# A change to a kernel

A Trainium2 kernel in raw Bass. Each change is traced through the code before it is run; then its result is given, and at the end why.

## The inputs

From the reference program:

~~~python
D_MODEL = 1024
BATCH = 1
SEQ = 512
DEPTH = 2
GRID_W = 64
CTX_LEN = 256
N_MIXERS = 3
CHUNK = 64
CONV_K = 3
Q_BLOCK = 128
ROPE_BASE = 10000.0
EPS = 1e-6
ADA_CHUNKS = 6
GDN_HEADS = 8
GDN_HEAD_K = 128
GDN_HEAD_V = 128
GDN_KW = GDN_HEADS * GDN_HEAD_K
GDN_VW = GDN_HEADS * GDN_HEAD_V
GDN_IN = 2 * GDN_KW + 2 * GDN_VW + 4 * GDN_HEADS
SSD_INNER = 2 * D_MODEL
SSD_HEAD_DIM = 64
SSD_HEADS = SSD_INNER // SSD_HEAD_DIM
SSD_GROUPS = 8
SSD_STATE = 128
SSD_GN = SSD_GROUPS * SSD_STATE
SSD_CONV_CH = SSD_INNER + 2 * SSD_GN
SSD_IN = SSD_INNER + SSD_CONV_CH + 2 * SSD_HEADS
MLA_HEADS = 16
MLA_NOPE = 64
MLA_ROPE = 32
MLA_V = 64
MLA_Q_RANK = 768
MLA_KV_RANK = 256
MLA_IN = MLA_Q_RANK + MLA_KV_RANK + MLA_ROPE
N_EXPERTS = 16
EXPERT_FF = 1024
EC_CAPACITY = 2
F32 = jnp.float32
DEPTH_2 = 1
SSM_WIDTH = D_MODEL // 2
SSM_GROUP = 16
SSM_GROUPS = SSM_WIDTH // SSM_GROUP
SSM_STATE = 64
DT_MIN = 1e-3
DT_MAX = 1e-1
CONV_CH = D_MODEL // 2
HEAD_DIM = 64
N_KV_HEADS = 2
def setup_inputs(seed=0):
    out = dict(first_inputs(seed))
    for name, value in second_inputs(seed + 1).items():
        if name != "x":
            out[name + "_2"] = value
    return out
def setup_inputs(seed=0):
    import zlib
    import numpy as np
    out = dict(_drawn_inputs(seed))
    spreads = {}
    factors = {'norm2_g': 2.678,
     'gdn_norm_g': 3.623,
     'ssd_conv_b': 4.507,
     'ssd_d': 3.591,
     'ssd_norm_g': 2.787,
     'mix_norm_g_2': 2.871,
     'ssm_lam_re_2': 200.0,
     'q_norm_g_2': 25.196,
     'k_norm_g_2': 29.177,
     'cmp_pe_2': 12.184,
     'ffn_norm_g_2': 12.97,
     'ssm_lam_im_2': 38.728,
     'ssm_b_re_2': 52.136,
     'ssm_b_im_2': 51.456,
     'ssm_c_re_2': 52.352,
     'ssm_c_im_2': 51.784,
     'ssm_log_dt_2': 41.296}
    for name, (base, spread) in spreads.items():
        noise = np.random.default_rng([zlib.crc32(name.encode()), seed]).standard_normal(out[name].shape)
        drawn = base * np.exp(spread * noise) if base else spread * noise
        out[name] = jnp.asarray(drawn.astype(out[name].dtype))
    for name, factor in factors.items():
        out[name] = (out[name] * factor).astype(out[name].dtype)
    return out
~~~

## The kernel

This version passes the check below. Parts that the changes do not touch are left out, as marked.

~~~python
from contextlib import ExitStack
import numpy as np
import concourse.bass as bass
from concourse import mybir
F32 = mybir.dt.float32
F32R = mybir.dt.float32r
ALU = mybir.AluOpType
ACT = mybir.ActivationFunctionType
AX = mybir.AxisListType
P = 128
D = 1024
KD = D // P
CTX, SEQ = 256, 512
# ... lines 14 to 38 left out
NCMP, CMPB = SEQ // 32, 32
WU, WCB, WCC, WCX, WQ = 0, 512, 1024, 1536, 2048
WKC, WVC, WKS, WVS, WKW, WVW, WNG, WMG = 2560, 2688, 2816, 2944, 3072, 3200, 3328, 3352
NST = 16
TURN = 6.2831850
GP_PRE, GP_CONV, GP_ACT, R_IN, GO = 48, 24, 48, 24, 8
HALF = dict(ssd=12, ssd_z=12 + 2 * SG, conv=20 + 2 * SG, mix=22 + 2 * SG, ffn=26 + 2 * SG)
JOBS = SEQ // P * NH * 2
# ... lines 47 to 52 stand in the diff
CHUNK = KD * CW
RING = 6
NARROW = 3
NEG = -1e30
# ... lines 57 to 84 left out
def weight_plan():
# ... lines 86 to 114 left out
    for part, pairs in enumerate(FF_PARTS):
# ... lines 116 to 122 left out
USED = {item: n + 1 for n, item in enumerate(PLAN)}
# ... lines 124 to 149 left out
    def do(self, ins, sem=None):
        sem = sem or self.steps
        self.count[sem.name] = self.count.get(sem.name, 0) + 1
        self.last = (sem, self.count[sem.name])
        ins.then_inc(sem, 1)
    def settle(self):
        self.eng.wait_ge(*self.last)
class Signals:
    def __init__(self, new):
# ... lines 159 to 161 left out
        self.vec_steps = new("vec_steps")
        self.act_steps = new("act_steps")
        self.pool_steps = new("pool_steps")
        self.w_used = new("w_used")
# ... lines 166 to 289 left out
        self.s5_b = new("s5_b")
        self.s5_w = new("s5_w")
        self.s5_x = new("s5_x")
        self.s5_y = new("s5_y")
        self.s5_yd = new("s5_yd")
        self.s5_gelu = new("s5_gelu")
        self.s5_u = new("s5_u")
        self.cv_cc = new("cv_cc")
        self.cv_out = new("cv_out")
# ... lines 299 to 305 left out
class States:
    def __init__(self, new):
        self.zr, self.zi = new(), new()
        self.wr, self.wi = new(), new()
        self.xr, self.xi = new(), new()
# ... lines 311 to 313 left out
def build(nc, A):
    with ExitStack() as stack:
        s = Signals(lambda name: stack.enter_context(nc.semaphore(name)))
        w_ready = s.w_ready
        with nc.sbuf_tensor("arena", [P, ARENA], F32) as arena:
            pass
        top = [0]
# ... lines 321 to 327 left out
        def carve(*shape):
            n = int(np.prod(shape))
            a = arena[:, top[0]:top[0] + n]
# ... lines 331 to 337 left out
        ps = stack.enter_context(nc.psum_tensor("ps", [P, 8, 512], F32))
        RT = carve(KD, N)
# ... lines 340 to 368 left out
        S = [carve(HG, P) for _ in range(2)]
# ... lines 370 to 393 left out
        tenth = [RT.rearrange("p a b -> p (a b)")[:, x * HG * P:(x + 1) * HG * P].rearrange("p (a b) -> p a b", a=HG) for x in range(12)]
        rX, rA = tenth[0:6], tenth[6:12]
        top[0] = gend - 4 * NT * 16
# ... lines 397 to 400 left out
        top[0] = g1
# ... lines 402 to 407 left out
        top[0] = arow_at
        arow = carve(2, 2 * CW)
        top[0] = gend
        arow_gdn = carve(2 * CW)
        top[0] = base
# ... lines 413 to 436 left out
        def rounded(name, *shape):
            top[0] += -top[0] % 8
            n = int(np.prod(shape))
# ... lines 440 to 445 left out
        top[0] = ARENA - N - EB * CAPX - 2 * NE - 4 * 8
# ... lines 447 to 453 left out
        top[0] = base + KD * NE * SLOTS
# ... lines 455 to 462 left out
        top[0] = base
# ... lines 464 to 467 left out
        ng = carve(4, 3 * NH)
        kcm = carve(NCMP)
        vcm = carve(P)
        hidc = carve(2, 4, NCMP)
# ... lines 472 to 477 stand in the diff
        asum = carve(96)
        anm = carve(96)
        mixed = carve(KD, SEQ)
        PTb = [mixed[:, 2 * x:2 * x + 2, :].rearrange("p a b -> p (a b)").rearrange("p (k x q) -> p k x q", x=2, q=P) for x in range(2)]
# ... lines 482 to 486 left out
        uT = carve(4, SEQ)
        yg = uT
        ycv = carve(4, SEQ)
        Pb = [(uT, ycv)[x // 2][:, 2 * (x % 2):2 * (x % 2) + 2, :] for x in range(4)]
        Ec, Es = carve(4, SEQ), carve(4, SEQ)
        Bbd = carve(2, 4, P)
        Cbd = carve(2, NST, 32)
        braw, craw = carve(2, 4, 64), carve(2, NST, 16)
        parb, parc = gs1[:, 0, 0, 0:2], gs1[:, 0, 0, 2:4]
        sk, ck, fk, fr = carve(9, NST), carve(9, NST), carve(9, NST), carve(9, NST)
        dt5, r5, f5, nr5, ni5, kr5, ki5, t5, den5 = (carve(NST) for _ in range(9))
# ... lines 498 to 503 stand in the diff
        mact = [kC, vC]
        mt1, mt2 = braw.rearrange("p a b c -> p (a b c)"), craw.rearrange("p a b c -> p (a b c)")
        top[0] = base + KD * N + 6 * N
# ... lines 507 to 515 left out
        f = arena[:, leading_at + 4 * CHUNK:leading_at + 6 * CHUNK].rearrange("p (a b) -> p a b", a=8)
# ... lines 517 to 519 left out
        top[0] = base + KD * N
# ... lines 521 to 536 left out
        s_tmp = arena[:, top[0]:top[0] + NT * 2 * SH].rearrange("p (t h) -> p t h", t=NT)
# ... lines 538 to 557 left out
        top[0] = g0
# ... lines 559 to 642 left out
        def lead(t, half):
            if half == 0:
                return [(0, 4, h_lead[0][:, :, t, :])]
            return [(0, KD - 5, h_lead[1][:, :, t, :]), (KD - 5, 1, h_lead_last[:, :, t, :])]
        def slot_view(slot, shape):
            n = int(np.prod(shape))
# ... lines 649 to 686 left out
        def row_parts(l, e):
            j = e % EB
            x = [(0, slice(CAPX * (j % 2), CAPX * (j % 2) + CAPX), slice(CAPX * h, CAPX * h + CAPX), slice(512 * h, 512 * h + 512)) for h in range(2)]
            c = [(1, slice(CAPC * j, CAPC * j + CAPC), slice(CAPC * q, CAPC * q + CAPC), slice(CW * q, CW * q + CW)) for q in range(4)]
            return x + (c if l == 0 else [])
        LAST_GATE = (2, 0)
        HIDDEN = [(slice(0, 512), 0, 1), (slice(512, 512 + CW), 2, 3)]
# ... lines 694 to 713 left out
        def _(sp):
# ... lines 715 to 728 left out
            def low_blocks(hg):
                for p in range(PAIRS):
# ... lines 731 to 741 left out
                    for u in range(2):
                        for j in range(HG):
                            for x, name in enumerate(("low_u", "low_t")):
# ... lines 745 to 754 left out
            for item in PLAN:
                if item == ADA[2][0]:
                    sp.wait_ge(s.const_in, 16)
                    sp.dma_start(RT, A["tokens"]).then_inc(s.const_in, 16)
                for hg in range(GH // HG):
                    if item == FIRST_OUT[hg]:
                        low_blocks(hg)
                    if item == RECUR_AT[hg]:
                        sp.wait_ge(s.r_o, 2 * PAIRS * (hg + 1))
                        sp.dma_start(RT, A["spill"] if hg else A["tokens"]).then_inc(s.rt_back, 16)
                if item == SPILL_AT:
                    sp.wait_ge(s.resid, 16)
                    sp.dma_start(A["spill"], RT).then_inc(s.spilled, 16)
# ... lines 768 to 774 left out
                if item == ("sx", 0):
                    sp.wait_ge(s.sc_free, 32)
                    sp.dma_start(A["spill"][:, :, CTX:N], RT[:, :, CTX:N]).then_inc(s.spilled, 16)
                if item == BACK_AT:
                    sp.wait_ge(s.w_used, USED[("sz", SI // CW - 1)])
                    sp.dma_start(RT[:, :, CTX:N], A["spill"][:, :, CTX:N]).then_inc(s.rt_back, 16)
            for m in range(KD):
                sp.wait_ge(s.resid, RES_SSD + KD * len(FF_PARTS) + m + 1)
                sp.dma_start(A["out"][m], RT[:, m, CTX:N]).then_inc(s.out_done, 16)
            sp.wait_ge(s.out_done, 16 * KD)
        @block.gpsimd
        def _(pool):
# ... lines 787 to 803 left out
            for d in range(2):
                for x, l in enumerate(LEVELS):
# ... lines 806 to 814 left out
            def low_inverse(n):
                block = lambda x, rows_: x[rows_, :].rearrange("p (r c) -> p r c", c=LOW)
                both, second = slice(0, 64), slice(32, 64)
# ... lines 818 to 847 left out
            def rest_tokens(l):
                tiles = list(range(XT0 if l else 0, NT))
                for i, (t, half) in enumerate([(t, half) for t in tiles for half in range(2)]):
                    pool.wait_ge(s.ht_lead, 12 * l + i + 1)
                    for first, count, high in lead(t, half):
                        at = (4 * half + first) * P
                        g.do(pool.tensor_tensor(h_lo[t][:, at:at + count * P].rearrange("p (m c) -> p m c", c=P),
# ... lines 855 to 877 left out
            def tables(b):
                if b >= 2:
                    pool.wait_ge(s.s5_x, 2 * b - 2)
# ... lines 881 to 900 left out
        def _(pe):
# ... lines 902 to 1211 left out
            def route(l):
# ... lines 1213 to 1224 left out
                def turn(i):
                    t, half = tiles[i // 2], i % 2
# ... lines 1227 to 1279 left out
            def experts(l):
# ... lines 1281 to 1350 left out
                def scatter(q):
                    pe.wait_ge(s.e_spot, SPOTS[l] * (q + 1) - 1 + SPOTS[0] * EB * l)
                    pe.wait_ge(s.e_ylo, NE * l + EB * (q + 1))
                    for m in range(KD):
                        if m >= 2:
                            pe.wait_ge(s.sc_free, acc + KD * q + m - 1)
                        for b in range(2):
                            for half, y in enumerate((Yxhi, Yxlo)):
                                mm = pe.matmul(ps[:, 6 + m % 2, :], y[:, b, m * P:(m + 1) * P], spot_x[:, b, :],
                                               start=(b == 0 and half == 0), stop=(b == 1 and half == 1))
                        if l == 0:
                            for half, y in enumerate((Ychi, Yclo)):
                                mm = pe.matmul(ps[:, 4 + m % 2, 0:CTX], y[:, m * P:(m + 1) * P], spot_c, start=(half == 0), stop=(half == 1))
# ... lines 1364 to 1392 left out
            def ssd_scalars():
                pe.wait_ge(s.tl_step, 2)
                for t in range(NT):
                    for d in range(2):
                        o = slice(64 * t + 32 * d, 64 * t + 32 * d + 32)
# ... lines 1398 to 1400 left out
                for st in range(4):
                    for d in range(2):
                        for half in range(2):
                            q = 64 * d + 32 * half
# ... lines 1405 to 1423 left out
            def ssd_tile(g, i, part):
# ... lines 1425 to 1438 left out
                if part == 0 or i < 3:
                    mm = split_product(ps[:, 4 + 2 * (i % 2) + part, 0:nn], item, state.w, slice(m * P, (m + 1) * P), slice(c0, c0 + nn), g == i == part == 0)
                    if part == (1 if i < 3 else 0):
                        mm.then_inc(s.w_used if i % 2 else s.half_done, 1)
            def ssd_tokens(g):
# ... lines 1444 to 1448 left out
                for t in range(NT):
                    if t >= 4:
                        pe.wait_ge(s.str_out, NT * g + t - 3)
                    c = slice(t * P, (t + 1) * P)
# ... lines 1453 to 1457 left out
            def ssd_scores(g, st):
# ... lines 1459 to 1461 left out
                for d in range(2):
                    cx = slice((CHUNK_OF[d][st] - XT0) * P, (CHUNK_OF[d][st] - XT0 + 1) * P)
# ... lines 1464 to 1525 left out
            def product(out, w, cols_, x, tiles, before=None):
                (wh, wl), (xh, xl) = w, x
                for k in range(tiles):
                    if before:
                        before(k)
                    for n, (a, b) in enumerate(((wh, xh), (wh, xl), (wl, xh))):
# ... lines 1532 to 1534 left out
            def ssd_out():
# ... lines 1536 to 1541 left out
                for i in range(16):
# ... lines 1543 to 1547 left out
                    mm = split_product(ps[:, i % 4, :], item, w, slice((i % 2) * P, (i % 2 + 1) * P), slice(CTX, N))
# ... lines 1549 to 1553 left out
                for m in range(KD):
# ... lines 1555 to 1558 left out
                    product(ps[:, m % 2, :], w, slice(0, P), (y_hi, y_lo), SI // P, split_ready).then_inc(s.w_used, 1)
# ... lines 1560 to 1572 left out
            def project2(w, banks, n=P):
                for i, bank in enumerate(banks):
# ... lines 1575 to 1632 left out
            def attention():
# ... lines 1634 to 1636 left out
                kv = lambda h: slice(HD * (h // 4), HD * (h // 4) + HD)
                for u in range(4 * NH):
                    qt, h = u // NH, u % NH // 2 + 4 * (u % 2)
                    at = NCMP * (4 * qt + h % 4)
                    mm = pe.matmul(ps[:, (7, 4)[h // 4], at:at + NCMP], qT[kv(h), h % 4, qt * P:(qt + 1) * P], kcm[kv(h), :], start=True, stop=True)
                mm.then_inc(s.ao_mm, 1)
                pe.matmul(ps[:, 6, 0:P], cRep, vcm[0:NCMP, :], start=True, stop=True).then_inc(s.ao_mm, 1)
                def scores(n):
# ... lines 1645 to 1647 left out
                    for x in range(2):
                        r = slice(HD * x, HD * x + HD)
                        mm = pe.matmul(ps[:, 2 * (n % 2) + x, 0:nk], qT[r, j, qt * P:(qt + 1) * P], (kS, kW)[b][r, 0:nk], start=True, stop=True)
                    mm.then_inc(s.at_s, 1)
                def turned(n):
                    pe.wait_ge(s.at_o, n + 1)
                    for c, blocks_ in turns_of(n):
                        if c >= 2:
                            pe.wait_ge(s.at_c, c - 1)
                        for y, kb in enumerate(blocks_):
# ... lines 1658 to 1667 left out
                def values(n):
# ... lines 1669 to 1671 left out
                    for c, blocks_ in turns_of(n):
                        pe.wait_ge(s.at_c, c + 1)
                        for kb in blocks_:
                            for x in range(2):
                                r = slice(HD * x, HD * x + HD)
# ... lines 1677 to 1688 left out
                        turned(n - 2)
                    if n >= 3:
                        values(n - 3)
            def s5_input():
# ... lines 1693 to 1716 stand in the diff
                if x == 2 and i >= 1:
                    pe.wait_ge(s.cv_cc, i)
                for k in range(KD):
                    mm = pe.matmul(ps[:, (3 * i + x) % 5, :], w[:, k, (i % 2) * P:(i % 2 + 1) * P], h2[:, k, :], start=(k == 0), stop=(k == KD - 1))
                return mm
            def mix_tile(m, x):
                if m == 0:
                    pe.wait_ge(*((s.cv_out, 3), (s.cv_out, 3), (s.cv_cc, 4), (s.cv_out, 4))[x])
                elif x == 1:
                    pe.wait_ge(s.mg_mix, m)
                bank = (12 + 4 * m + x) % 5
                if x < 2:
                    project2(take(("mg", 1 + x, m)), [bank]).then_inc(s.w_used, 1)
                else:
                    w, src = take((("cvo", "nso")[x - 2], m)), (ycv, oA)[x - 2]
# ... lines 1732 to 1734 left out
            def branches():
                for u in range(UNITS):
# ... lines 1737 to 1740 left out
                        n = 3
                    else:
                        tile = lambda x: mix_tile(u - 4, x)
                        n = 4
# ... lines 1745 to 1752 stand in the diff
                        if u % 2:
# ... lines 1754 to 1769 stand in the diff
                            mm = pe.matmul(ps[:, b + 1 + x, :], w[:, 4 * x + k, :], yg[:, k, :], start=(k == 0), stop=(k == 3))
                    mm.then_inc(s.w_used, 1)
                pe.wait_ge(s.mg_mix, 2 * KD)
# ... lines 1773 to 1781 left out
            def ffn():
                for part, pairs in enumerate(FF_PARTS):
                    for n in pairs:
                        w = take_halves(("fg", n)), take_halves(("fu", n))
                        for x in range(2):
# ... lines 1787 to 1789 left out
                            for b in range(2):
# ... lines 1791 to 1794 left out
                                mm = product(ps[:, 2 * (i % 2) + b, :], w[b], slice(x * P, (x + 1) * P), (h2_hi, h2_lo), KD, split_ready)
# ... lines 1796 to 1800 left out
                    for m in range(KD):
# ... lines 1802 to 1804 left out
                        product(ps[:, 4 + m % 2, :], take_halves(("fd", part, m)), slice(0, P), (f_hi, f_lo), 2 * len(pairs)).then_inc(s.w_used, 1)
# ... lines 1806 to 1821 left out
        def _(act):
            a = Lane(act, s.act_steps)
            def norm(call, sets, layer=None, which=None):
                for k in range(KD):
# ... lines 1826 to 1828 left out
                    a.do(act.activation(nsqb[k % 4][:, c0:c1], RT[:, k, c0:c1], ACT.Square), s.nsq)
                act.wait_ge(s.nsq_sum, KD * call + KD)
                for j, (c0, nn, _) in enumerate(sets):
# ... lines 1832 to 1838 left out
                for k in range(KD):
                    for j, (c0, nn, v) in enumerate(sets):
# ... lines 1841 to 1853 left out
            def ada_row(b):
# ... lines 1855 to 1859 left out
                a.do(act.activation(ada_row_of(b), ps[:, ada_banks(b)[0], :], ACT.Copy), s.ada_row)
# ... lines 1861 to 1865 left out
            a.do(act.activation(tail[:, CTX:N], ps[0:4 * GH, 4, :], ACT.Copy))
            a.do(act.activation(tail[:, 0:CTX], ps[0:4 * GH, 5, 0:CTX], ACT.Copy), s.tl_in)
# ... lines 1868 to 1875 left out
            def gdn_scalars():
# ... lines 1877 to 1879 left out
                a.do(act.activation(rows0[:, 0:512], ps[:, 4, :], ACT.Copy), s.tl_rows)
                a.do(act.activation(rows0[:, 512:768], ps[:, 5, 0:256], ACT.Copy), s.tl_rows)
            def project(hg):
                for i in range(14):
                    if i < 12:
# ... lines 1885 to 1891 left out
                        a.do(act.activation(p[:, 1 + CTX + 1:1 + CTX + 1 + SEQ], ps[:, 2 * (i % 2), :], ACT.Copy), s.gp_pre)
                        a.do(act.activation(p[:, 1:1 + CTX], ps[:, 2 * (i % 2) + 1, 0:CTX], ACT.Copy), s.gp_pre)
# ... lines 1894 to 1915 left out
            def recurrence(hg):
# ... lines 1917 to 1920 left out
                halves_ = lambda u: (slice(64 * u, 64 * u + 64), slice(64 - 64 * u, 128 - 64 * u))
# ... lines 1922 to 1933 left out
                for p in range(PAIRS):
# ... lines 1935 to 1938 left out
                    for u in units:
                        one, two = halves_(u)
                        act.wait_ge(s.r_y, 2 * (3 * n + 2) + u + 1)
                        a.do(act.activation(rY[u][two, :, one], ps[two, own(p, u), 0:64 * HG].rearrange("p (j c) -> p j c", j=HG), ACT.Copy), s.r_u)
                    for u in units:
                        one, two = halves_(u)
                        act.wait_ge(s.r_tu, 2 * (3 * n + 2) + u + 1)
                        a.do(act.activation(rU[2 * (p % 2) + u][one, :, two], ps[one, own(p, u) + 1, 0:64 * HG].rearrange("p (j c) -> p j c", j=HG),
                                            ACT.Copy, scale=-1.0), s.r_u)
                    for u in units:
                        act.wait_ge(s.r_w, 2 * n + u + 1)
                        a.do(act.activation(flat(rX[2 * (p % 3) + u]), ps[:, own(p, u), :], ACT.Copy, scale=-1.0), s.r_nw)
# ... lines 1951 to 1953 left out
                    for u in units:
                        act.wait_ge(s.r_vn, 2 * n + u + 1)
                        a.do(act.activation(flat(vB[u]), ps[:, own(p, u) + 1, :], ACT.Copy), s.r_vnc)
            def gdn_out(hg):
                act.wait_ge(s.r_state, 12 * hg + 12)
                for j in range(HG):
# ... lines 1960 to 1966 left out
                    for b, (c0, nn, _) in enumerate((XSET, CSET)):
# ... lines 1968 to 1974 left out
                    for b, (c0, nn, _) in enumerate((XSET, CSET)):
# ... lines 1976 to 1983 left out
            def route(l):
                tiles = list(range(XT0 if l else 0, NT))
                act.wait_ge(s.lg_mm, 2 * l + 1)
                for c0, nn, vec in MSETS[l]:
                    a.do(act.activation(rk[0:NE, c0:c0 + nn], ps[0:NE, (2, 4)[vec], 0:nn], ACT.Copy), s.sm_exp if vec or l else None)
# ... lines 1989 to 1992 left out
                for i, (t, half) in enumerate([(t, half) for t in tiles for half in range(2)]):
# ... lines 1994 to 1996 left out
                    a.do(act.activation(turned_h[:, i % 8, :], ps[:, 6 + i % 2, :], ACT.Copy))
                    for first, count, high in lead(t, half):
                        a.do(act.activation(high, ps[:, 6 + i % 2, first * P:(first + count) * P].rearrange("p (m c) -> p m c", c=P), ACT.Copy),
# ... lines 2000 to 2004 left out
                for m in range(KD):
                    for b in ((2, 0, 1) if l == 0 else (0, 1)):
                        act.wait_ge(s.ga_mm, i + 1)
                        bank = ps[:, (i - (0, 24)[l]) % 4, :]
                        if b < 2:
                            a.do(act.activation(xs[:, m, 8 * b:8 * b + 8, 0:CAPX], bank.rearrange("p (e c) -> p e c", c=CAPX), ACT.Copy), s.ga_copied)
                        else:
                            a.do(act.activation(xs[:, m, :, CAPX:ns], bank.rearrange("p (e c) -> p e c", c=CAPC), ACT.Copy), s.ga_copied)
                        i += 1
            def experts(l):
# ... lines 2015 to 2020 left out
                def turned_hidden(e):
                    act.wait_ge(s.e_turn, NE * l + e + 1)
                    for x, (to, rows_) in enumerate(turned_views(l)):
                        a.do(act.activation(to, rows_, ACT.Copy), s.e_ht if x == len(MSETS[l]) - 1 else None)
                def lead_rows(e):
# ... lines 2026 to 2028 left out
                    for which, to, at, c in row_parts(l, e):
                        high = (Yxhi[to, e % EB // 2, c], Ychi[to, c])[which]
                        a.do(act.activation(high, ps[at, 4 + which, 0:c.stop - c.start], ACT.Copy), s.e_yhi if c.stop == D and which == len(MSETS[l]) - 1 else None)
# ... lines 2032 to 2043 left out
            def ssd_scalars():
# ... lines 2045 to 2055 left out
                a.do(act.activation(s_rows0, ps[:, 1, :], ACT.Copy), s.tl_rows)
            def chunk_lead(item):
# ... lines 2058 to 2061 left out
                a.do(act.activation(high, slot_view(place(item), shape_of(item)), ACT.Copy), s.w_lead)
            def ssd_copy(g, i):
# ... lines 2064 to 2070 left out
                a.do(act.activation(p[:, CTX + 2:N + 2], ps[:, b, :], ACT.Copy), s.gp_pre)
                if i < 3:
                    a.do(act.activation(p[:, 1:CTX + 1], ps[:, b + 1, 0:CTX], ACT.Copy), s.gp_pre)
# ... lines 2074 to 2082 left out
            def ssd_tokens(g):
                if g in ADA_SSD:
                    ada_row(ADA_SSD[g])
                for t in range(NT):
                    act.wait_ge(s.str_mm, NT * g + t + 1)
                    a.do(act.activation(s_xtok[g % 2][:, t, :], ps[:, 4 + t % 4, 0:2 * P], ACT.Copy))
                    a.do(act.activation(s_Btok[g % 2][:, t, :], ps[:, 4 + t % 4, 2 * P:3 * P], ACT.Copy), s.str_out)
# ... lines 2090 to 2125 left out
            def ssd_out():
                for n in range(2):
                    chunk_lead(("sz", n))
                for i in range(17):
# ... lines 2130 to 2139 left out
                    if i >= 1:
# ... lines 2141 to 2145 left out
                        a.do(act.activation(yT[:, j, :], yT[:, j, :], ACT.Copy, scale=col("snorm", j)), s.sz_n)
# ... lines 2147 to 2159 left out
            def values():
                for n in range(3):
                    act.wait_ge(s.w_used, USED[("bv", n)])
                    if n < 2:
                        a.do(act.activation(vS[:, n, :, :].rearrange("p a b -> p (a b)"), ps[:, n, :], ACT.Copy), s.bv_out)
                    else:
                        a.do(act.activation(ng.rearrange("p a b -> p (a b)"), ps[:, n, 0:4 * 3 * NH], ACT.Sigmoid), s.bv_out)
            def queries_keys():
# ... lines 2168 to 2178 left out
                for i in range(4):
                    a.do(act.activation(dst[i], ps[:, i, :], ACT.Copy), s.bq_copy)
# ... lines 2181 to 2183 left out
                for n in range(4):
                    act.wait_ge(s.w_used, USED[("bk", n)])
                    if n < 2:
                        a.do(act.activation(dst[4 + n], ps[:, 4 + n, :], ACT.Copy), s.bq_copy)
                    else:
                        tokens = ps[:, 4 + n, :].rearrange("p (n two) -> p two n", two=2)
                        for kv in range(2):
                            for par in range(2):
                                a.do(act.activation((kC, vC)[n - 2][HD * par:HD * par + HD, CW * kv:CW * kv + CW], tokens[HD * kv:HD * kv + HD, par, :], ACT.Copy),
# ... lines 2193 to 2198 left out
            def compress():
# ... lines 2200 to 2202 left out
                for which in range(2):
                    act.wait_ge(s.bc_sum, which + 1)
                    a.do(act.activation(hidc[:, which, :, :].rearrange("p a b -> p (a b)"), ps[:, 6 + which, 0:4 * NCMP], ACT.Copy), s.bc_act)
                act.wait_ge(s.w_used, USED[("c2",)])
                a.do(act.activation(kcm, ps[:, 0, 0:NCMP], ACT.Copy), s.bc_act)
                a.do(act.activation(vcm[0:NCMP, :], ps[0:NCMP, 1, 0:P], ACT.Copy), s.bc_act)
# ... lines 2209 to 2213 left out
            def attention():
                act.wait_ge(s.bc_vec, 4)
                a.do(act.activation(cP, cP, ACT.Exp), s.bc_act)
                for n in range(UNITS2 + 3):
                    if n < UNITS2:
# ... lines 2219 to 2222 left out
                        for x in range(2):
                            c = slice(2 * n + x, 2 * n + x + 1)
                            a.do(act.activation(Pb[n % 4][:, x, 0:nk], ps[:, 2 * (n % 2) + x, 0:nk], ACT.Exp, bias=anm[:, c], accum_out=asum[:, c]), s.at_e if x else None)
                    if n == 1:
                        act.wait_ge(s.ao_mm, 3)
                        a.do(act.activation(cPT, ps[:, 7, :], ACT.Copy), s.bc_act)
                    if 2 <= n < UNITS2 + 2:
# ... lines 2230 to 2232 left out
                        for c, blocks_ in turns_of(m):
                            act.wait_ge(s.at_t, c + 1)
                            k0, k1 = blocks_[0], blocks_[-1] + 1
                            a.do(act.activation(PTb[m % 2][:, k0:k1].rearrange("p k x q -> p (k x q)"), ps[:, 4 + c % 2, 0:2 * P * (k1 - k0)], ACT.Copy), s.at_c)
                    if n >= 10 and n % 8 == 2:
                        qt = n // 8 - 1
                        act.wait_ge(s.at_v, 8 * (qt + 1))
                        a.do(act.activation(oA[:, :, qt * P:(qt + 1) * P], ps[:, 6 + qt % 2, :].rearrange("p (c q) -> p c q", c=4), ACT.Copy), s.ao_copy)
            def s5_prepare():
                act.dma_start(braw, A["s5b"].rearrange("x p a b -> p x a b")).then_inc(s.router_in, 16)
                act.dma_start(craw, A["s5c"].rearrange("x p a b -> p x a b")).then_inc(s.router_in, 16)
                a.do(act.activation(dt5, col("logdt", 0, NST), ACT.Exp), s.s5_act)
                act.wait_ge(s.s5_ang, 1)
                a.do(act.activation(r5, t5, ACT.Exp), s.s5_act)
                act.wait_ge(s.s5_ang, 2)
                a.do(act.activation(sk, fk, ACT.Sin, scale=TURN), s.s5_act)
                a.do(act.activation(ck, fr, ACT.Sin, scale=TURN), s.s5_act)
            def s5_input():
# ... lines 2251 to 2256 stand in the diff
                        act.wait_ge(s.w_used, USED[("cb", i // 2)])
                    else:
                        act.wait_ge(s.half_done, HALF["conv"] + i // 2 + 1)
                    if i:
                        act.wait_ge(s.cv_out, i)
                    a.do(act.activation(ccs, ps[:, (3 * i) % 5, :], ACT.Copy), s.cv_cc)
# ... lines 2263 to 2268 left out
            def mix():
                for t in range(4):
                    act.wait_ge(s.s5_yd, t + 1)
                    a.do(act.activation(yg[:, t, :], yg[:, t, :], ACT.Gelu_apprx_tanh), s.s5_gelu)
                for m in range(KD):
                    b = 3 * (m % 2)
                    for x, item in enumerate([("mg", 0, m), ("glu", m)]):
# ... lines 2276 to 2304 left out
        def _(dve):
# ... lines 2306 to 2318 left out
            def norm(call, sets, gain, dst):
                dve.wait_ge(s.nrt, nrt0[call] + len(sets))
                for j, (c0, nn, _) in enumerate(sets):
                    v.do(dve.reciprocal(nrsb[:, c0:c0 + nn], nrtb[:, c0:c0 + nn]))
                v.settle()
                for k in range(KD):
                    if call == 0 and k == 2:
                        ada_out(2)
                    for j, (c0, nn, vec) in enumerate(sets):
                        v.do(dve.scalar_tensor_tensor(out=dst[:, k, c0:c0 + nn], in0=RT[:, k, c0:c0 + nn],
# ... lines 2329 to 2410 left out
            def recurrence(hg):
# ... lines 2412 to 2417 left out
                cs = lambda p, u: slice(tile(p, u) * P, tile(p, u) * P + P)
                last = lambda u: (P - 1, 0)[u]
                def table(dst, kinds, p, sem):
                    r = slice(0, 32 * kinds)
# ... lines 2422 to 2447 left out
                def views(x):
                    b = 1 << LEVELS[x]
                    half = lambda y, odd: y.rearrange("p j (n two b) -> p (j n) two b", two=2, b=b)[:, :, odd, :]
# ... lines 2451 to 2453 left out
                    return half, bank, part, block
                def level_y(p, u, x):
                    n, (half, bank, part, block) = hg * PAIRS + p, views(x)
                    dve.wait_ge(s.r_y, 2 * (3 * n + x) + u + 1)
                    v.do(dve.tensor_tensor(part(rY[u], u), part(g3(own(p, u)), u), block(u), ALU.mult), s.r_ym)
                def level_update(p, u, x):
                    n, (half, bank, part, block) = hg * PAIRS + p, views(x)
                    z = 2 * (p % 2) + u
                    dve.wait_ge(s.r_tu, 2 * (3 * n + x) + u + 1)
                    v.do(dve.tensor_tensor(half(rT[z], u), half(rT[z], u), bank(own(p, u) + 1, u), ALU.subtract))
                    v.do(dve.scalar_tensor_tensor(out=half(rU[z], 1 - u), in0=bank(own(p, u), 1 - u), scalar=rmask[:, u, x:x + 1],
                                                  in1=half(rU[z], 1 - u), op0=ALU.mult, op1=ALU.add), s.r_l)
# ... lines 2466 to 2540 left out
            def gdn_out(hg):
# ... lines 2542 to 2553 left out
                for m in range(KD):
# ... lines 2555 to 2559 left out
                    for b, (c0, nn, vec) in enumerate((XSET, CSET)):
                        x = RT[:, m, c0:c0 + nn]
# ... lines 2562 to 2569 left out
            def route(l):
# ... lines 2571 to 2575 left out
                both = slice(0, CROWS + NE if l == 0 else NE)
# ... lines 2577 to 2590 left out
                for c0, nn, vec in MSETS[l]:
                    rows_ = slice(CROWS * vec, CROWS * vec + NE)
                    v.do(dve.tensor_copy(w[rows_, 0:nn], ps[0:NE, (2, 4)[vec], 0:nn]))
                v.settle()
                for n in range(CAPX // 8):
                    if n == 2:
                        ada_out(ADA_ROUTE[l])
                    rows_ = both if n < CAPC // 8 else slice(0, NE)
# ... lines 2599 to 2757 left out
            def ssd_step(g, st):
                tile = [CHUNK_OF[d][st] for d in range(2)]
                hs = [slice(32 * d + SR * g, 32 * d + SR * g + SR) for d in range(2)]
                nx, ns = 4 * g + st - 2, 5 * g + st
                xt = [s_xtok[g % 2][:, t, :].rearrange("p (r c) -> p r c", r=SR) for t in tile]
                if st >= 2:
# ... lines 2764 to 2768 left out
                    for d in range(2):
                        cx = slice((tile[d] - XT0) * P, (tile[d] - XT0 + 1) * P)
# ... lines 2771 to 2826 left out
            def ssd_out():
# ... lines 2828 to 2854 left out
                for m in range(KD):
# ... lines 2856 to 2860 left out
                    x = RT[:, m, CTX:N]
# ... lines 2862 to 2871 left out
            def norm2(call, gain, dst):
# ... lines 2873 to 2875 left out
                for k in range(KD):
                    v.do(dve.scalar_tensor_tensor(out=dst(k), in0=RT[:, k, CTX:N], scalar=col(gain, k), in1=nrsb[:, CTX:N],
                                                  op0=ALU.mult, op1=ALU.mult), s.nstt)
            def tt(out, a_, b_, op, sem=None):
                v.do(dve.tensor_tensor(out, a_, b_, op), sem)
# ... lines 2881 to 2885 left out
            def s5_prepare():
                re, im = col("lamre", 0, NST), col("lamim", 0, NST)
# ... lines 2888 to 2891 left out
                ts(f5, f5, 1.0 / (2.0 * np.pi), ALU.mult)
# ... lines 2893 to 2940 left out
                kr = kr5.unsqueeze(2).to_broadcast([P, NST, 16])
                ki = ki5.unsqueeze(2).to_broadcast([P, NST, 16])
# ... lines 2943 to 2947 left out
                for x in range(2):
                    blocks(Bbd[:, x, :, :].rearrange("p t (two c) -> p t two c", two=2), braw[:, x, :, :], parb)
                for x, (f1, f2) in enumerate(((kr, ki), (ki, kr))):
# ... lines 2951 to 2959 left out
                    blocks(Cbd[:, x, :, :].rearrange("p t (two c) -> p t two c", two=2), c1t, parc)
# ... lines 2961 to 3043 left out
            def s5_step(st):
                z = S5
                if st < NST:
                    c, si = Ec[:, st % 4, :], Es[:, st % 4, :]
                    if st % 2 == 0:
                        dve.wait_ge(s.s5_tab, st // 2 + 1)
                    dve.wait_ge(s.s5_b, st + 1)
                    br, bi = ps[:, 5, :], ps[:, 6, :]
                    v.settle()
                    tt(z.t1, br, c, ALU.mult)
                    tt(z.t2, bi, si, ALU.mult)
                    tt(z.t3, bi, c, ALU.mult)
                    tt(z.t4, br, si, ALU.mult, s.s5_w)
                    v.settle()
                    tt(z.zr, z.t1, z.t2, ALU.add)
                    tt(z.zi, z.t3, z.t4, ALU.subtract)
                    v.settle()
                    r = r5[:, st:st + 1].to_broadcast([P, SEQ])
                    v.do(dve.tensor_tensor_scan(z.wr, r, z.zr, 0.0, ALU.mult, ALU.add))
                    v.do(dve.tensor_tensor_scan(z.wi, r, z.zi, 0.0, ALU.mult, ALU.add))
                    v.settle()
                    tt(z.t1, z.wr, c, ALU.mult)
                    tt(z.t2, z.wi, si, ALU.mult)
                    tt(z.t3, z.wr, si, ALU.mult)
                    tt(z.t4, z.wi, c, ALU.mult)
                    v.settle()
# ... lines 3070 to 3076 stand in the diff
                    v.do(dve.scalar_tensor_tensor(out=yg[:, t, :], in0=uT[:, t, :], scalar=col("ssmd", t), in1=ps[:, 7, :],
                                                  op0=ALU.mult, op1=ALU.add), s.s5_yd)
            def conv_unit(i):
                dve.wait_ge(s.cv_cc, i + 1)
# ... lines 3081 to 3090 left out
                tt(ycv[:, i, :], cvt, bank(2), ALU.mult, s.cv_out)
            def mix_unit(m):
# ... lines 3093 to 3095 left out
                v.settle()
                tt(mt1, mact[0], bank(2), ALU.mult)
                tt(mt2, mact[1], bank(3), ALU.mult)
                v.settle()
# ... lines 3100 to 3113 stand in the diff
                    dve.wait_ge(s.mg_act, 2 * KD + 2 * m + 2)
                    v.settle()
                    tt(mt1, mact[1], ps[:, b + 1, :], ALU.mult)
                    v.settle()
# ... lines 3118 to 3120 left out
                for m in range(KD):
# ... lines 3122 to 3125 left out
                    x = RT[:, m, CTX:N]
                    tt(x, x, ps[:, m % 2, :], ALU.add, s.resid)
            units = [[x for x in FFN if x[0] != "fd" and x[1] == n] if kind else [("fd", part, n)]
                     for part, pairs in enumerate(FF_PARTS) for kind, over_ in ((1, pairs), (0, range(KD))) for n in over_]
# ... lines 3130 to 3136 left out
            def ffn():
# ... lines 3138 to 3140 left out
                for u, unit in enumerate(units):
                    if u + 1 < len(units):
                        split_unit(u + 1)
                    if unit[0][0] == "fd":
                        _, part, m = unit[0]
                        dve.wait_ge(s.w_used, USED[unit[0]])
                        x = RT[:, m, CTX:N]
# ... lines 3148 to 3157 left out
            norm2(4, "final", lambda k: RT[:, k, CTX:N])
# ... lines 3159 to 3170 left out
def pack_cols(i):
    def chan(a, lead=()):
        a = np.asarray(a)
        n = a.shape[-1] // P
        a = a.reshape(a.shape[:-1] + (n, P))
        return np.moveaxis(a, -1, 0)
    def row(a):
        a = np.asarray(a).reshape(1, -1)
        return np.broadcast_to(a, (P, a.shape[1]))
    c2 = np.stack([np.asarray(i["c"])[0], np.asarray(i["c_ctx"])])
    cols = dict(
        cvec=np.pad(np.moveaxis(chan(c2), 1, 2), ((0, 0), (0, 0), (0, 30))),
        ada_b=chan(i["ada_b"]), norm1=chan(i["norm1_g"]), norm2=chan(i["norm2_g"]),
        final=chan(i["final_norm_g"]), mixn=chan(i["mix_norm_g_2"][0]), ffnn=chan(i["ffn_norm_g_2"][0]),
        gconv=np.moveaxis(chan(i["gdn_conv_w"][0]), 1, 2), galog=row(i["gdn_a_log"]), gdtb=row(i["gdn_dt_bias"]),
        gnorm=chan(i["gdn_norm_g"][0]),
        sconv=np.moveaxis(chan(i["ssd_conv_w"][0]), 1, 2), sconvb=chan(i["ssd_conv_b"][0]),
        salog=row(i["ssd_a_log"]), sdtb=row(i["ssd_dt_bias"]),
        sd=chan(np.repeat(np.asarray(i["ssd_d"][0]), SP_)), snorm=chan(i["ssd_norm_g"][0]),
    )
    g = lambda a: np.asarray(a)[0].reshape(16, P).T
    cols.update(
        lamre=g(i["ssm_lam_re_2"]), lamim=g(i["ssm_lam_im_2"]),
        logdt=np.repeat(np.asarray(i["ssm_log_dt_2"])[0], 64).reshape(16, P).T,
        ssmd=chan(i["ssm_d_2"][0]), conv2=np.moveaxis(chan(i["conv_w_2"][0]), 1, 2),
        qn=np.concatenate([np.asarray(i["q_norm_g_2"])[0]] * 2)[:, None],
        kn=np.concatenate([np.asarray(i["k_norm_g_2"])[0]] * 2, axis=1).T,
        pe=np.asarray(i["cmp_pe_2"])[0].reshape(2, CMPB // 2, P).transpose(2, 0, 1),
    )
    out = np.empty((P, NCOLS), np.float32)
    for k, (a, w) in AT.items():
        out[:, a:a + w] = np.asarray(cols[k]).reshape(P, w)
    return out
WEIGHTS = ["ada_w", "router_w", "moe_w_gate", "moe_w_up", "moe_w_down", "gdn_w_in", "gdn_w_out", "ssd_w_in",
           "ssd_w_out", "w_in_2", "ssm_w_glu_2", "conv_w_out_2", "cmp_w1_2", "cmp_w2_2", "nsa_w_o_2", "w_out_2",
           "ffn_w_gate_up_2", "ffn_w_down_2"]
def lay_out(inputs):
# ... lines 3208 to 3213 stand in the diff
        a = np.asarray(inputs[n])
        if n == "ssd_w_in":
            a = a[0].reshape(KD, P, -1).transpose(1, 0, 2)
            wide = lambda x: x.reshape(P, KD, -1, CW).transpose(2, 0, 1, 3)
            b, c = (a[:, :, 2 * SI + SG * P * x:2 * SI + SG * P * (x + 1)].reshape(P, KD, SG, P) for x in range(2))
            parts = dict(x=wide(a[:, :, SI:2 * SI]), z=wide(a[:, :, 0:SI]), tail=a[:, :, 6144:6208],
                         bc=np.concatenate([b, c], axis=3).transpose(2, 0, 1, 3))
            arrays.update({"ssd_w_" + k: np.ascontiguousarray(x) for k, x in parts.items()})
# ... lines 3222 to 3228 left out
        arrays[n] = np.ascontiguousarray(a)
    return arrays
def kernel(**inputs):
    import concourse.bacc as bacc
    from concourse.bass_utils import run_bass_kernel_spmd
    arrays = {n: np.ascontiguousarray(a) for n, a in lay_out(inputs).items()}
# ... lines 3235 to 3242 left out
    return np.ascontiguousarray(np.asarray(got).reshape(D, SEQ).T)[None]
~~~

## The check

Each version is built for the chip and then run in the instruction-level simulator with its race detector on. The run must end, and the outputs must be finite and agree with the reference within bounds. A version can fail by a data race, a semaphore race, a deadlock, NaN or inf, wrong values, a read of memory that it has not written, or a refusal by the build. The simulator fills memory that was never written with NaN and refuses most reads of bytes that still belong to an earlier tile. The race detector takes semaphore waits and drains, with what follows from them, as order. Queue order serves between TensorE's matmuls and transposes, except in the row-tile case below; on another engine it does not order a compute instruction's write after an earlier compute instruction's read, whatever the distance. It also counts as data races, when nothing orders them, two engines on one PSUM bank and 32-partition quadrant, reads included; two matmuls from different row tiles of one tiling mode into one bank and quadrant; and two Pool instructions in which different Q7 cores both read or both write the same 16 partitions, the cores being counted from each operand's start partition. A wait on an engine's compute instruction covers its earlier compute instructions. Most reads of SBUF or PSUM bytes last written under another tensor's name are refused, padding included.

## Change 1, to the kernel above

~~~diff
--- before.py
+++ after.py
@@ -47,6 +47,8 @@
 UNITS2 = JOBS // 2
 H2 = SI // P
 UNITS = 4 + KD
+STEP_AT = {(u, half): None for u in range(UNITS) for half in range(2) if half == 0 or (u >= 4 and u % 2 == 0) or u == UNITS - 1}
+STEP_AT = {at: st for st, at in enumerate(STEP_AT)}
 ROUND = 12582912.0
 ARENA = 53200
 CW = 256
@@ -472,6 +474,7 @@
         cmask = carve(4, NCMP)
         ones64 = carve(P)
         qg = gs1[:, 0, 0, 4:5]
+        btmp_at = top[0]
         btmp = carve(4 * SEQ)
         bsq = [btmp[:, x * SEQ:(x + 1) * SEQ] for x in range(2)]
         brt = [btmp[:, (2 + x) * SEQ:(3 + x) * SEQ] for x in range(2)]
@@ -498,6 +501,8 @@
         c1t, c2t = carve(NST, 16), carve(NST, 16)
         S5 = States(lambda: carve(SEQ))
         S5.t1, S5.t2 = kS, kW
+        S5.xis = [S5.xi, arena[:, btmp_at + 3 * SEQ + 2:btmp_at + 4 * SEQ + 2]]
+        u_rolled = [RT[:, 2 * t:2 * t + 2, 0:CTX] for t in range(4)]
         S5.t3, S5.t4 = (vS[:, i].rearrange("p a b -> p (a b)") for i in range(2))
         pt1, pt2 = carve(2, CW), carve(2, CW)
         ccs, cvt, zpad = btmp[:, 0:SEQ], btmp[:, SEQ:2 * SEQ], btmp[:, 2 * SEQ:3 * SEQ + 2]
@@ -1693,24 +1698,30 @@
                 pe.wait_ge(s.ao_copy, 4)
                 for n in range(2):
                     project2(take(("bu", n)), [2 * n, 2 * n + 1]).then_inc(s.w_used, 1)
-                pe.wait_ge(s.s5_u, 4)
+                pe.wait_ge(s.s5_u, 3)
                 pe.wait_ge(s.s5_ang, 3)
             def s5_step(st):
                 if st < NST:
                     q = slice(32 * (st % 4), 32 * (st % 4) + 32)
                     if st:
                         pe.wait_ge(s.s5_w, st)
-                    for x in range(2):
-                        mm = pe.matmul(ps[:, 5 + x, :], Bbd[q, x, st // 4, :], uT[q, st // 4, :], start=True, stop=True)
-                    mm.then_inc(s.s5_b, 1)
+                    rolled = 32 * ((st + 2) % 4)
+                    if st == 0:
+                        pe.wait_ge(s.s5_u, 12)
+                    pe.matmul(ps[:, 5, :], Bbd[q, 0, st // 4, :], uT[q, st // 4, :], start=True, stop=True)
+                    pe.matmul(ps[:, 6, :], Bbd[rolled:rolled + 32, 1, st // 4, :], u_rolled[st // 4][rolled:rolled + 32, :, :],
+                              start=True, stop=True).then_inc(s.s5_b, 1)
                 if st >= 1:
                     j = st - 1
                     q = slice(32 * (j % 4), 32 * (j % 4) + 32)
                     pe.wait_ge(s.s5_x, st)
                     if j % 4 == 0 and j:
                         pe.wait_ge(s.s5_yd, j // 4)
-                    pe.matmul(ps[q, 7, :], Cbd[:, 0, j, :], S5.xr, start=True, stop=False)
-                    pe.matmul(ps[q, 7, :], Cbd[:, 1, j, :], S5.xi, start=False, stop=True).then_inc(s.s5_y, 1)
+                    mm = pe.matmul(ps[q, 7, :], Cbd[:, 0, j, :], S5.xr, start=True, stop=False)
+                    for i in ((), (j - 1,), (j - 1,), (j - 1, j))[j % 4]:
+                        r = slice(32 * (i % 4), 32 * (i % 4) + 32)
+                        mm = pe.matmul(ps[r, 7, :], Cbd[:, 1, i, :], S5.xis[i % 2], start=False, stop=True)
+                    mm.then_inc(s.s5_y, 1)
             def conv_tile(i, x, w):
                 if x == 0 and i >= 2:
                     pe.wait_ge(s.cv_out, i - 1)
@@ -1745,8 +1756,7 @@
                     mm = tile(0)
                     if n == 4:
                         tile(1)
-                    if 2 * u <= NST:
-                        s5_step(2 * u)
+                    s5_step(STEP_AT[u, 0])
                     for x in range(n - 2, n):
                         mm = tile(x)
                     if n == 3:
@@ -1754,16 +1764,17 @@
                             mm.then_inc(s.w_used, 3)
                         else:
                             mm.then_inc(s.half_done, 1)
-                    if 2 * u + 1 <= NST:
-                        s5_step(2 * u + 1)
+                    if (u, 1) in STEP_AT:
+                        s5_step(STEP_AT[u, 1])
             def mix():
-                pe.wait_ge(s.s5_gelu, 4)
                 pe.wait_ge(s.mg_mix, KD)
                 for m in range(KD):
                     if m >= 2:
                         pe.wait_ge(s.mg_mix, KD + m - 1)
                     b = 3 * (m % 2)
                     project2(take(("mg", 0, m)), [b]).then_inc(s.w_used, 1)
+                    if m == 0:
+                        pe.wait_ge(s.s5_gelu, 4)
                     w = take(("glu", m))
                     for x in range(2):
                         for k in range(4):
@@ -2251,6 +2262,8 @@
                 for t in range(4):
                     act.wait_ge(s.w_used, USED[("bu", t // 2)])
                     a.do(act.activation(uT[:, t, :], ps[:, t, :], ACT.Copy), s.s5_u)
+                    for r in (0, 64):
+                        a.do(act.activation(u_rolled[t][r:r + 64], ps[64 - r:128 - r, t, :].rearrange("p (a b) -> p a b", a=2), ACT.Copy), s.s5_u)
             def branches():
                 for i in range(4):
                     if i % 2:
@@ -3070,7 +3083,7 @@
                     if st:
                         dve.wait_ge(s.s5_y, st)
                     tt(z.xr, z.t1, z.t2, ALU.subtract)
-                    tt(z.xi, z.t3, z.t4, ALU.add, s.s5_x)
+                    tt(z.xis[st % 2], z.t3, z.t4, ALU.add, s.s5_x)
                 if st % 4 == 0 and st:
                     t = st // 4 - 1
                     dve.wait_ge(s.s5_y, st)
@@ -3100,14 +3113,13 @@
                 tt(mixed[:, m, :], mt1, mt2, ALU.add, s.mg_mix)
             def branches():
                 for u in range(UNITS):
-                    if 2 * u <= NST:
-                        s5_step(2 * u)
+                    s5_step(STEP_AT[u, 0])
                     if u < 4:
                         conv_unit(u)
                     else:
                         mix_unit(u - 4)
-                    if 2 * u + 1 <= NST:
-                        s5_step(2 * u + 1)
+                    if (u, 1) in STEP_AT:
+                        s5_step(STEP_AT[u, 1])
             def mix():
                 for m in range(KD):
                     b = 3 * (m % 2)
@@ -3208,6 +3220,7 @@
     tokens = np.concatenate([np.asarray(inputs["ctx"])[0], np.asarray(inputs["x"])[0]])
     pair = lambda a: np.asarray(a)[0]
     s5b = np.stack([pair(inputs[n]).transpose(0, 2, 1).reshape(4, P, 64).transpose(1, 0, 2) for n in ("ssm_b_re_2", "ssm_b_im_2")])
+    s5b[1] = np.roll(s5b[1], 64, axis=0)
     s5c = np.stack([pair(inputs[n]).transpose(0, 2, 1).reshape(NST, P, 16).transpose(1, 0, 2) for n in ("ssm_c_re_2", "ssm_c_im_2")])
     arrays = {"s5b": s5b, "s5c": s5c, "tokens": np.ascontiguousarray(tokens.T.reshape(KD, P, N).transpose(1, 0, 2)), "cols": pack_cols(inputs)}
     for n in WEIGHTS:
~~~

### Trace

1. The hunks in order:
 - `STEP_AT` maps (unit, half) to a scan step.
 - `btmp_at` records where `btmp` starts.
 - `S5.xis` adds a second imaginary state buffer at `btmp_at + 3*SEQ + 2`. `u_rolled` places four [128, 2, 256] views in `RT` columns 0:CTX.
 - PE `s5_input` waits `s5_u` 3 instead of 4.
 - PE `s5_step` reads a second row tile for bank 6 and delays the imaginary products into bank 7.
 - PE and DVE `branches` schedule steps through `STEP_AT`.
 - PE `mix` moves its `s5_gelu` wait after the first `project2`.
 - ACT `s5_input` adds two shifted copies per tile, each counting on `s5_u`.
 - DVE writes `z.xis[st % 2]`.
 - The host rolls `s5b[1]` by 64 partitions.

2. `STEP_AT`, with UNITS = 4 + 8 = 12. Half 0 exists for all twelve units. Half 1 exists for u = 4, 6, 8, 10 and 11. That gives 17 keys, numbered 0..16. By hand: u=0..3 give 0..3, u=4 gives 4 and 5, u=5 gives 6, u=10 gives 13 and 14, u=11 gives 15 and 16. NST = 16, so steps 0..15 plus the tail step 16 are all issued, on both PE and DVE.

3. Host roll and shifted copy. `s5b` is [2, 128, 4, 64], so `np.roll(s5b[1], 64, axis=0)` puts row p-64 at row p. The copies are r=0: PSUM partitions 64:128 to SBUF 0:64; r=64: 0:64 to 64:128. So `u_rolled[t][p]` is u[(p+64)%128]. At st=1, `q` = 32:64 and `rolled` = 96; rows 96:128 of both operands hold original rows 32:64. At st=3, `rolled` = 32 and holds 96:128. Does the block-diagonal mask `parb` break? Its two columns match the two 64-wide halves of a 128-column block, for groups of 16 channels; 64 rows are four groups, an even shift, so parity is kept. `kr5` and `ki5` act on the C side along the NST axis, not on B rows. The product is unchanged.

4. Legality of the copies and products. Each copy starts at 0 or 64 with 64 partitions; the kernel's kC copies already shift partitions on ACT. Source and destination are both [64, 2, 256] fp32. The moving operand [32, 2, 256] has 512 elements per partition against the 512 columns of bank 6. Its partitions come from dim 0 and both operands start at the same 32-multiple, as the Trainium skill's TensorE page asks for a row tile.

5. Are banks 0..3 released before PE overwrites them? `s5_u` now rises three per tile, reaching 12. The wait for 3 covers all three reads of bank 0. Unit 0 issues `tile(0)` into bank (3*0+0)%5 = 0, then `s5_step(0)` waits `s5_u` 12, and only then tiles 1 and 2 go to banks 1 and 2. Unit 1 uses 3, 4 and 0, with `cv_cc` 1 guarding bank 0. The first `uT` and `u_rolled` reads also follow the wait for 12. Closed.

6. Row tiles. At step 0, bank 5 is written from row tile 0 and bank 6 from row tile 64, different banks. The PSUM page's warning concerns different row tiles in one bank and quadrant. Step 1 changes both tiles, but `pe.wait_ge(s.s5_w, st)` comes first; `s5_w` fires on the fourth DVE multiply, which covers the earlier reads of banks 5 and 6. Step 0's products precede those reads through `s5_b`.

7. Delayed imaginary products. The tuple gives j%4 = 0: none; 1: j-1; 2: j-1; 3: j-1 and j. For j=0..3 the i values are none, 0, 1, and 2 with 3. Each i appears exactly once, with `Cbd[:, 1, i]`, rows `32*(i%4)` and buffer i%2. Does the start of quadrant 1 clear quadrant 0's partial sum? The Trainium skill's PSUM page says a first matmul clears bits of the bank only on the quadrants it writes. Quadrant 0 keeps its bits, so the late product adds. For j=3, quadrant 2 adds and quadrant 3 adds after its own start.

8. Overwrites of the state buffers. DVE at step st waits `s5_y` st before writing `z.xr` and `z.xis[st % 2]`. That count means j = st-1 is finished, and that j consumed i = st-2, the last occupant of the same buffer. At st=2, state 0 was read in j=1, covered by `s5_y` 2. At st=4, buffer 0 holds state 2, read in j=3, covered by 4. At st=15, state 13 was read in j=14, covered by 15. The last j=15 reads states 14 and 15 in buffers 0 and 1, and DVE writes neither at step 16. The PE reads follow `s5_x` j+1, which covers earlier writes too.

9. Bank 7 evacuation. DVE at st=4 waits `s5_y` 4, so all four quadrants are complete. PE waits `s5_yd` 1 before j=4 starts quadrant 0. At the end, `s5_y` 16 precedes the last read.

10. Placement of buffer 1. `btmp` has 2048 floats; the buffer occupies offsets 1538..2049. `zpad` is 1024..1537 inclusive, so they touch without overlapping. The final two floats fall on `asum[:, 0:2]`, the carve after `btmp`. Attention sums are finished: PE waits `ao_copy` 4 before the input projection, and `s5_b` carries that order to DVE; `v.settle()` orders DVE's own earlier accesses. `brt` is likewise a temporary of the earlier norms.

11. `RT` columns 0:CTX. The views use k pairs 0..7 and 256 columns each. Final `norm2`, residual additions and output DMA all use CTX:N, as do the last spill and return. Whether a left-out line keeps something in those columns is not visible; no printed line of this stage reads them. PE reads only bytes that ACT wrote first, all 128 partitions.

12. Progress. PE at u=4 issues steps 4 and 5. Step 5 waits `s5_x` 5, from DVE's step 4 at the start of its unit 4, whose `s5_b` 5 and `s5_y` 4 came from PE step 4. DVE's `mix_unit(0)` needs the tiles issued before PE step 5. At u=5, `mix_tile(1, 1)` waits `mg_mix` 1, which DVE supplies before its step 5. At u=11, both engines run 15, the mixer, then 16. Pool `tables(b)` waits `s5_x` 2b-2, independent of units. No cycle appears.

13. The moved `s5_gelu` wait. For m=0, `project2` writes bank 0 and does not read `yg`. `mg_mix` KD already releases the earlier bank users. The `glu` matmuls read `yg` only after `s5_gelu` 4. The ACT gelus need `s5_yd`, which needs PE step 16, issued before `mix`.

14. The riskiest new access is the reused imaginary buffer under delayed reads; `dve.wait_ge(s.s5_y, st)` closes it. The reduced `s5_u` wait is closed by the wait for 12 in step 0. The remaining doubt is the unseen occupancy of `RT` context columns and any unseen waiter on `s5_u`. The forecast is a pass.

Verdict before the run: it passes the check (chance of passing: 85 in 100).

### Result

The version failed with a data race.

~~~text
RaceCondition: Single-core race (core 0)
READ(arena) without proper synchronization with prior op WRITE(arena) which is DVE instruction #2367, but this READ is only synchronized with DVE instructions through #2362.
Prior Instruction I-26526 : DVE TensorTensor wait:S[vec_steps]>=1126 out=[dt.float32@arena_set+40192:[[53200, 128], [1, 512]]] in=[dt.float32@arena_set+30784:[[53200, 128], [1, 512]], dt.float32@ps_set+512:[[4096, 128], [1, 512]]] op=AluOpType.mult  update:S[cv_out]++1
Current Instruction I-16975 :  PE Matmult out=[dt.float32@ps_set+2048:[[4096, 128], [1, 512]]] in=[dt.float32@arena_set+40192:[[53200, 128], [1, 512]], dt.float32@arena_set+10640:[[53200, 128], [1, 128]]] start_tensor_calc=False stop_tensor_calc=True tile_size=(128, 128) tile_position=(0, 0)  update:S[w_used]++1
~~~

## Trying a fix

The PE matmul reads arena+40192 into ps+2048, bank 4. DVE wrote those bytes in the multiply of `conv_unit(3)` that raises `cv_out`. The reader is `mix_tile(0, 2)`: its bank is (12+2)%5 = 4, and its last product reads `ycv[:, 3, :]`. Its wait is only `(s.cv_cc, 4)`, an ACT copy that frees the bank. Before the change, PE step 8 in unit 4 waited `s5_w` 8, from DVE step 7, issued after `conv_unit(3)`. The `STEP_AT` call makes it step 4, whose waits of 4 on `s5_w` and `s5_x` reach only DVE step 3, ahead of `conv_unit(3)`. The repair must order all of `ycv` before x = 2. Changing that tuple entry keeps the new schedule; the x = 3 wait comes too late.

~~~diff
--- before.py
+++ after.py
@@ -1733,5 +1733,5 @@
             def mix_tile(m, x):
                 if m == 0:
-                    pe.wait_ge(*((s.cv_out, 3), (s.cv_out, 3), (s.cv_cc, 4), (s.cv_out, 4))[x])
+                    pe.wait_ge(*((s.cv_out, 3), (s.cv_out, 3), (s.cv_out, 4), (s.cv_out, 4))[x])
                 elif x == 1:
                     pe.wait_ge(s.mg_mix, m)
~~~

`cv_out` 4 follows the DVE write of `ycv[:, 3, :]`, and `conv_unit(3)` itself waits `cv_cc` 4, so bank 4 stays released. That unit needs only PE tiles of unit 3 and DVE step 3, all supplied before this wait, so no cycle forms. The other printed bank reuses have their own waits. Remaining risks are order lost in left-out lines of ACT or DVE through the thinner step schedule, and the earlier occupants of the `RT` context columns. Chance of passing: 86 in 100.

The patched version passed the check.

The run confirms that the race is gone and no second fault shows; the patched version was not run on a chip. It cures the fault and keeps the schedule, but products k = 0 to 2, whose `ycv` operands need only `cv_out` 3 and whose bank needs only `cv_cc` 4, now wait too. "needs only PE tiles of unit 3 and DVE step 3" omits ACT's `ccs` copy. "have their own waits" is false, for example, for `mix_tile(1, 0)`, whose bank 1 rests on the earlier `cv_out` 4, and for `mix_tile(2, 0)`, whose bank 0 rests on the earlier `mg_mix` 1.

## Why change 1 failed

The deciding rule is that a read on one engine of what another wrote needs a wait that reaches the write. The Trainium skill's architecture overview gives it by calling unsynchronised concurrent access to the same memory a real hazard. Before the change, the scan step between tiles 1 and 2 of unit 4 supplied that wait by accident: its `pe.wait_ge(s.s5_x, st)` asked for 8, the end of DVE step 7. A chip could read stale `ycv`.

The trace in hindsight. Step 12 is where it went wrong. It ran unit 4 only for cycles and said "DVE's `mix_unit(0)` needs the tiles issued before PE step 5", without asking what tiles 2 and 3 of `mix_tile(0, x)` read and which wait covers it. Step 2 had the new numbering, but treated it as a count of steps and never compared the order that each step's wait had supplied to its neighbours.

The printed tuple `((s.cv_out, 3), (s.cv_out, 3), (s.cv_cc, 4), (s.cv_out, 4))[x]` beside `(ycv, oA)[x - 2]` showed x=2 reading `ycv` under an ACT semaphore. Step 14 ranked the state buffer as the riskiest access and missed this one.

Step 8 also overstates: its sentence that j = st-1 consumed i = st-2 is false at st = 5, 9 and 13, where j%4 = 0 takes no imaginary product and state st-2 was read one step earlier, in j = st-2. `s5_y` st still covers that read, so its conclusion holds. Steps 7 and 9, on the accumulation and evacuation of bank 7, hold.

To carry over. When steps of one chain are rescheduled among other work on two engines, recount for each neighbouring read which wait reaches its producer, because a wait inside the moved step may have been the only one. A wait that frees a PSUM bank need not cover the SBUF operand of the same matmul.
